# A change to a kernel

A Trainium2 kernel in Tile for eight cores. Each change is traced through the code before it is run; then its result is given, and at the end why.

## The inputs

From the reference program:

~~~python
D_MODEL = 1024
BATCH = 1
SEQ = 512
DEPTH = 2
CONV_WIDTH = D_MODEL
CONV_K = 3
HEAD_DIM = 64
V_HEAD_DIM = 2 * HEAD_DIM
N_DIFF_HEADS = D_MODEL // V_HEAD_DIM
QK_WIDTH = N_DIFF_HEADS * 2 * HEAD_DIM
ATTN_WIDTH = N_DIFF_HEADS * V_HEAD_DIM
ROT_DIM = HEAD_DIM // 4
ROPE_THETA = 500000.0
Q_BLOCK = 128
D_FF = ((8 * D_MODEL // 3 + 255) // 256) * 256
NORM_EPS = 1e-6
N_BRANCHES = 2
IN_WIDTH = 3 * CONV_WIDTH + 2 * QK_WIDTH + ATTN_WIDTH + N_BRANCHES * D_MODEL
kernel_name = "hybrid_gated_conv_diffattn_macaron_encoder"
_drawn_inputs = setup_float32
def setup_float32(seed: int = 0) -> dict:
    key = jax.random.key(0)
    ks = jax.random.split(key, 14)
    nrm = jax.random.normal
    D = D_MODEL
    return {
        "x": nrm(ks[0], (BATCH, SEQ, D), jnp.float32),
        "w_in": nrm(ks[1], (DEPTH, D, IN_WIDTH), jnp.float32) * D ** -0.5,
        "b_gate": nrm(ks[2], (DEPTH, N_BRANCHES * D), jnp.float32) * 0.01,
        "conv_w": nrm(ks[3], (DEPTH, CONV_K, CONV_WIDTH), jnp.float32) * CONV_K ** -0.5,
        "w_conv_out": nrm(ks[4], (DEPTH, CONV_WIDTH, D), jnp.float32) * CONV_WIDTH ** -0.5,
        "w_attn_out": nrm(ks[5], (DEPTH, ATTN_WIDTH, D), jnp.float32) * ATTN_WIDTH ** -0.5,
        "lam_vec": nrm(ks[6], (DEPTH, 4, HEAD_DIM), jnp.float32) * 0.1,
        "subln_w": 1.0 + 0.02 * nrm(ks[7], (DEPTH, V_HEAD_DIM), jnp.float32),
        "w_o": nrm(ks[8], (DEPTH, D, D), jnp.float32) * D ** -0.5,
        "ffn1_w13": nrm(ks[9], (DEPTH, D, 2 * D_FF), jnp.float32) * D ** -0.5,
        "ffn1_w2": nrm(ks[10], (DEPTH, D_FF, D), jnp.float32) * D_FF ** -0.5,
        "ffn2_w13": nrm(ks[11], (DEPTH, D, 2 * D_FF), jnp.float32) * D ** -0.5,
        "ffn2_w2": nrm(ks[12], (DEPTH, D_FF, D), jnp.float32) * D_FF ** -0.5,
        "norm_w": 1.0 + 0.02 * nrm(ks[13], (DEPTH, 6, D), jnp.float32),
    }
def setup_float32(seed=0):
    import zlib
    import numpy as np
    out = dict(_drawn_inputs(seed))
    spreads = {}
    factors = {'b_gate': 8.0, 'subln_w': 3.994}
    for name, (base, spread) in spreads.items():
        noise = np.random.default_rng([zlib.crc32(name.encode()), seed]).standard_normal(out[name].shape)
        drawn = base * np.exp(spread * noise) if base else spread * noise
        out[name] = __import__('jax').numpy.asarray(drawn.astype(out[name].dtype))
    for name, factor in factors.items():
        out[name] = (out[name] * factor).astype(out[name].dtype)
    return out
def setup_inputs():
    return {k: jnp.asarray(v).astype(jnp.bfloat16) for k, v in setup_float32(0).items()}
~~~

## The kernel

This version passes the check below.

~~~python
import math
import ml_dtypes
import numpy as np
import concourse.bass as bass
from concourse import mybir
BF = mybir.dt.bfloat16
F32 = mybir.dt.float32
I32 = mybir.dt.int32
ALU = mybir.AluOpType
ACTF = mybir.ActivationFunctionType
AX = mybir.AxisListType
SEQ, D, DEPTH, NK = 512, 1024, 2, 8
DFF, FS = 2816, 352
FBLK = [(0, 128), (128, 128), (256, 96)]
EPS = 1e-6
GROUPS = [list(range(8))]
MAGIC = 0x5F3759DF
def input_shard_spec():
    ax = ("core_a", "core_b", "hbm")
    return {
        "x": (None, ax, None),
        "conv_w": (None, None, ax),
        "ffn1_w2": (None, ax, None),
        "ffn2_w2": (None, ax, None),
    }
def _tables():
    pos = np.arange(SEQ, dtype=np.float32)
    inv = (500000.0 ** (-np.arange(0, 16, 2, dtype=np.float32) / 16)).astype(np.float32)
    ang = pos[:, None] * inv[None, :]
    cos, sin = np.cos(ang), np.sin(ang)
    order = np.arange(SEQ).reshape(8, 2, 32).transpose(1, 0, 2).reshape(-1)
    cos, sin = cos[order], sin[order]
    c = np.ones((128, SEQ), np.float32)
    s = np.zeros((128, SEQ), np.float32)
    perm = np.zeros((128, 128), np.float32)
    for g in (0, 64):
        for i in range(8):
            c[g + i] = c[g + 8 + i] = cos[:, i]
            s[g + i] = s[g + 8 + i] = sin[:, i]
            perm[g + 8 + i, g + i] = -1.0
            perm[g + i, g + 8 + i] = 1.0
    out = np.concatenate([np.eye(128, dtype=np.float32), perm, np.full((128, 128), 1.0 / 1024, np.float32), c, s], axis=1)
    return out.astype(ml_dtypes.bfloat16)
def kernel(tc, ins, outs):
    nc = tc.nc
    V, S, T, G, SY = nc.vector, nc.scalar, nc.tensor, nc.gpsimd, nc.sync
    out = outs[0]
    pid = SY.partition_id()
    table = nc.inline_tensor(_tables(), name="consts")
    from contextlib import ExitStack
    es = ExitStack()
    with es:
        cp = es.enter_context(tc.sbuf_pool(name="const", bufs=1))
        wp = es.enter_context(tc.sbuf_pool(name="weights", bufs=1))
        sp = es.enter_context(tc.sbuf_pool(name="work", bufs=2))
        hp = es.enter_context(tc.sbuf_pool(name="xch", bufs=1))
        pp = es.enter_context(tc.psum_pool(name="psum", bufs=1))
        xin = cp.tile([64, D], BF, name="xin")
        S.dma_start(out=xin[:], in_=ins["x"][0])
        con = cp.tile([128, 384], BF, name="con")
        S.dma_start(out=con[:], in_=table[:, 0:384])
        ident, perm, ones = con[:, 0:128], con[:, 128:256], con[:, 256:384]
        vecs = cp.tile([128, 128], BF, name="vecs")
        V.memset(vecs[:], 0.0)
        S.dma_start(out=vecs[0:96, :], in_=ins["norm_w"][:, :, :].rearrange("l i (c p) -> (l i c) p", p=128))
        S.dma_start(out=vecs[96:102, :], in_=ins["conv_w"][:, :, :].rearrange("l k p -> (l k) p"))
        S.dma_start(out=vecs[102:104, :], in_=ins["subln_w"][:, :])
        for l in range(DEPTH):
            SY.dma_start(out=vecs[104 + 2 * l:106 + 2 * l, :], in_=ins["b_gate"][l, bass.ds(pid * 256, 256)].rearrange("(g p) -> g p", p=128))
        lamv = cp.tile([128, DEPTH * 4 * 64], BF, name="lamv")
        tab = cp.tile([128, 2 * SEQ], BF, name="tab")
        tabc, tabs = tab[:, 0:SEQ], tab[:, SEQ:2 * SEQ]
        pending = []
        last_mm = [None]
        def queue(us, dst, src):
            pending.append((us, dst, src))
        def release(us):
            while us > 0 and pending:
                c, dst, src = pending.pop(0)
                d = SY.dma_start(out=dst, in_=src)
                if last_mm[0] is not None:
                    tc.add_manual_dep(d.ins, last_mm[0].ins.name, mybir.DependencyInfo(mybir.DependencyClass.Sync, mybir.DependencyReason.DATA), reason="pace weight loads")
                us -= c
        def mm(*args, **kw):
            last_mm[0] = T.matmul(*args, **kw)
        def load_ffn(nm, l):
            src = ins[nm + "_w13"]
            ws = []
            for kk in range(4):
                w = wp.tile([128, 2, 2, FS], BF, name="w13_%d" % kk, tag="w13_%d" % kk, bufs=2)
                for gu in range(2):
                    queue(0.55, w[:, :, gu, :], src[l, kk * 256:(kk + 1) * 256, bass.ds(pid * FS + gu * DFF, FS)].rearrange("(k p) n -> p k n", p=128))
                ws.append(w)
            w2 = wp.tile([128, 3, D], BF, name="w2", tag="w2", bufs=2)
            queue(1.6, w2[:, 0:2, :], ins[nm + "_w2"][l, 0:256, :].rearrange("(k p) n -> p k n", p=128))
            queue(0.6, w2[0:96, 2, :], ins[nm + "_w2"][l, 256:352, :])
            return ws, w2
        def load_z(l):
            wz = {}
            for s in (3, 4, 5, 1, 2, 6, 0):
                n = 256 if s == 6 else 128
                wz[s] = wp.tile([128, 8, n], BF, name="wz%d" % s, tag="wz%d" % s, bufs=1)
                queue(1.46, wz[s][:], ins["w_in"][l, :, bass.ds(pid * n + s * D, n)].rearrange("(k p) n -> p k n", p=128))
            return wz
        def load_wo(l):
            wo = []
            for nm in ("w_conv_out", "w_attn_out", "w_o"):
                w = wp.tile([128, 8, D], BF, name=nm, tag=nm, bufs=1)
                for q in range(4):
                    queue(1.6, w[:, q * 2:q * 2 + 2, :], ins[nm][l, q * 256:q * 256 + 256, :].rearrange("(k p) n -> p k n", p=128))
                wo.append(w)
            return wo
        hT = [hp.tile([128, 8, 8, 32], BF, name="hT%d" % h) for h in range(2)]
        rs = [hp.tile([128, 8, 8, 32], BF, name="rs%d" % h) for h in range(2)]
        pk = hp.tile([128, 8, 2, 3, 32], BF, name="pk")
        at = [hp.tile([128, 8, 32], BF, name="at%d" % h) for h in range(2)]
        fin = [hp.tile([128, 8, 256], BF, name="fin%d" % h) for h in range(2)]
        shared = [t[:] for t in (*hT, *rs, pk, *at, *fin)]
        n_x = 12 + 8 + 2 + 4 + 2
        cc = es.enter_context(tc.collective(replica_groups=GROUPS, shared_outs=shared, sems=n_x))
        slots = iter(cc.sems)
        def xchg(dst, src, **pat):
            s = next(slots)
            inc = cc.remote_dma_broadcast_einops(dst, src, remote_sem=s, **pat)
            cc.wait_inc(s, inc, acquire=[dst])
        def ps(tag, shape, dt=F32):
            return pp.tile(shape, dt, name="ps_" + tag, tag=tag, bufs={"mm": 3, "sc": 2, "rd": 1, "sm": 1, "tr": 1}[tag])
        lam_init = [0.8 - 0.6 * math.exp(-0.3 * l) for l in range(DEPTH)]
        def late_constants():
            S.dma_start(out=tab[:], in_=table[:, 384:384 + 2 * SEQ])
            S.dma_start(out=lamv[:], in_=ins["lam_vec"][:, :, :].rearrange("l a d -> (l a d)").partition_broadcast(128))
            lam_prod = cp.tile([128, DEPTH * 2, 64], F32, name="lam_prod")
            lv = lamv[:].rearrange("p (a b d) -> p a b d", b=2, d=64)
            G.tensor_tensor(lam_prod[:], lv[:, :, 0, :], lv[:, :, 1, :], op=ALU.mult)
            lam_s = cp.tile([128, DEPTH * 2], F32, name="lam_s")
            V.tensor_reduce(lam_s[:], lam_prod[:], axis=AX.X, op=ALU.add)
            lam_e = cp.tile([128, DEPTH * 2], F32, name="lam_e")
            S.activation(lam_e[:], lam_s[:], ACTF.Exp)
            lev = lam_e[:].rearrange("p (l b) -> p l b", b=2)
            V.tensor_tensor(neglam[:], lev[:, :, 1], lev[:, :, 0], op=ALU.subtract)
            for l in range(DEPTH):
                V.tensor_scalar(neglam[:, l:l + 1], neglam[:, l:l + 1], -lam_init[l], None, op0=ALU.add)
                V.tensor_scalar(subw[:, l:l + 1], cv[:, 102 + l:103 + l], 1.0 - lam_init[l], None, op0=ALU.mult)
        def nw(l, i, half):
            t = cvh if half else cv
            b = (l * 6 + i) * 8
            return t[:, b:b + 8].unsqueeze(2).to_broadcast([128, 8, 32])
        def rsqrt(v, shape):
            y = sp.tile([128] + shape, F32, name="rq_y", tag="rq_y%d" % shape[-1])
            t = sp.tile([128] + shape, F32, name="rq_t", tag="rq_t%d" % shape[-1])
            V.tensor_scalar(t[:].bitcast(I32), v[:].bitcast(I32), 1, None, op0=ALU.arith_shift_right)
            V.tensor_scalar(y[:].bitcast(I32), t[:].bitcast(I32), -1, MAGIC, op0=ALU.mult, op1=ALU.add)
            for _ in range(2):
                V.tensor_tensor(t[:], y[:], y[:], op=ALU.mult)
                V.scalar_tensor_tensor(t[:], t[:], -0.5, v[:], op0=ALU.mult, op1=ALU.mult)
                V.scalar_tensor_tensor(y[:], t[:], 1.5, y[:], op0=ALU.add, op1=ALU.mult)
            return y
        def ssq_mm(sq):
            p = ps("sm", [128, 32])
            for k in range(8):
                mm(p[:], ones, sq[:, k, :], start=(k == 0), stop=(k == 7))
            return p
        def rstd_of(p):
            v = sp.tile([128, 32], F32, name="rstd_v")
            V.tensor_scalar(v[:], p[:], EPS, None, op0=ALU.add)
            return rsqrt(v, [32])
        def bc(y):
            return y[:].unsqueeze(1).to_broadcast([128, 8, 32])
        class Stream:
            def __init__(self, gen):
                self.gen, self.at, self.done, self.join, self.extra = gen, 0.0, False, None, 0.0
        streams = []
        clock = [0.0]
        def spawn(gen, front=True):
            st = Stream(gen)
            st.at = clock[0]
            streams.insert(len(streams) - 1, st) if front and streams else streams.append(st)
            return st
        def run():
            while streams:
                for st in streams:
                    if st.join is not None and st.join.done:
                        st.at = max(st.at, st.join.at + st.extra)
                        st.join = None
                live = [st for st in streams if st.join is None]
                ready = [st for st in live if st.at <= clock[0] + 1e-9]
                if not ready:
                    clock[0] = min(st.at for st in live)
                    continue
                st = ready[0]
                try:
                    k, a, *more = next(st.gen)
                except StopIteration:
                    st.done = True
                    st.at = clock[0]
                    streams.remove(st)
                    continue
                if k == "pe":
                    clock[0] += a
                elif k == "w":
                    st.at = clock[0] + a
                else:
                    st.join, st.extra = a, more[0] if more else 0.0
        def pre_norm(h, l, i):
            sq = sp.tile([128, 8, 32], BF, name="sq")
            S.activation(sq[:], xT[h][:], ACTF.Square)
            xw = sp.tile([128, 8, 32], F32, name="xw")
            V.tensor_tensor(xw[:], xT[h][:], nw(l, i, False), op=ALU.mult)
            yield "w", 0.55
            p = ssq_mm(sq)
            yield "pe", 0.2
            r = rstd_of(p)
            hs = sp.tile([128, 8, 32], BF, name="hs")
            V.tensor_tensor(hs[:], xw[:], bc(r), op=ALU.mult)
            xchg(hT[h][:].rearrange("p r k t -> p r (k t)"), hs[:].rearrange("p k t -> p (k t)"), repeat="R p f -> S p R f")
            yield "w", 4.0
        def post_norm(h, f, l, i, half, last=False):
            sq = sp.tile([128, 8, 32], BF, name="sq")
            S.activation(sq[:], f, ACTF.Square)
            fw = sp.tile([128, 8, 32], F32, name="fw")
            V.tensor_tensor(fw[:], f, nw(l, i, half), op=ALU.mult)
            yield "w", 0.55
            p = ssq_mm(sq)
            yield "pe", 0.2
            r = rstd_of(p)
            t = sp.tile([128, 8, 32], F32, name="pt")
            V.tensor_tensor(t[:], fw[:], bc(r), op=ALU.mult)
            if last:
                o = sp.tile([128, 8, 32], BF, name="xo")
                V.tensor_tensor(o[:], t[:], xT[h][:], op=ALU.add)
                xo[h] = o
            else:
                V.tensor_tensor(xT[h][:], t[:], xT[h][:], op=ALU.add)
            yield "w", 1.9
        def mvh(h, k):
            return hT[h][:, :, k, :]
        def as_rt(ap):
            return ap.rearrange("p (r t) -> p r t", t=32)
        def ffn(h, wts, rel=()):
            rel = list(rel)
            ws, w2 = wts
            acts = []
            for b, (o, m) in enumerate(FBLK):
                p = ps("mm", [128, 2, 256])
                for gu in range(2):
                    for k in range(8):
                        mm(as_rt(p[0:m, gu, :]), ws[k // 2][:, k % 2, gu, o:o + m], mvh(h, k), start=(k == 0), stop=(k == 7))
                    if rel:
                        release(rel.pop(0))
                    yield "pe", 1.05
                sg = sp.tile([128, 256], BF, name="sg")
                S.activation(sg[0:m, :], p[0:m, 0, :], ACTF.Silu)
                a = sp.tile([128, 256], BF, name="act%d" % b, tag="act%d" % b)
                V.tensor_tensor(a[0:m, :], sg[0:m, :], p[0:m, 1, :], op=ALU.mult)
                acts.append(a)
            sb = sp.tile([128, 8, 8, 32], BF, name="sb")
            for j in range(4):
                p = ps("mm", [128, 2, 256])
                for jj in range(2):
                    c = (2 * j + jj) * 128
                    for b, (o, m) in enumerate(FBLK):
                        mm(p[:, jj, :], w2[0:m, b, c:c + 128], acts[b][0:m, :], start=(b == 0), stop=(b == 2))
                dst = sb[:, :, 2 * j:2 * j + 2, :].rearrange("p s j t -> p j s t")
                src = p[:].rearrange("p j (s t) -> p j s t", t=32)
                if j % 2:
                    V.tensor_copy(dst, src)
                else:
                    S.copy(dst, src)
                if rel:
                    release(rel.pop(0))
                yield "pe", 0.8
            xchg(rs[h][:].rearrange("p r k t -> p r (k t)"), sb[:].rearrange("p s k t -> p s (k t)"), rearrange="R p S f -> S p R f")
        def ffn_chain(h, l, i, nxt):
            yield "w", 3.6
            f = ps("rd", [128, 8, 32])
            for r in range(8):
                mm(f[:].rearrange("p k t -> p (k t)"), ident, rs[h][:, r].rearrange("p k t -> p (k t)"), start=(r == 0), stop=(r == 7))
            yield "pe", 1.05
            last = nxt is None
            yield from post_norm(h, f[:], l, i, True, last=last)
            if not last:
                yield from pre_norm(h, *nxt)
                return
            pt = ps("tr", [128, 2, 128], BF)
            for k in range(8):
                T.transpose(pt[32 * (k // 2):32 * (k // 2) + 32, k % 2, :], xo[h][:, k, :], ident)
            fo = sp.tile([128, 256], BF, name="fo")
            V.tensor_copy(fo[:], pt[:].rearrange("p a b -> p (a b)"))
            xchg(fin[h][:], fo[:], repeat="R p f -> S p R f")
            yield "w", 3.0
            dst = out[0].rearrange("(r h t) (j c) -> h j t r c", h=2, t=32, c=256)
            for j in range(4):
                (SY if j % 2 else S).dma_start(out=dst[h, j], in_=fin[h][32 * j:32 * j + 32, :, :])
        def proj(h, w, p):
            for k in range(8):
                mm(as_rt(p), w[:, k, :], mvh(h, k), start=(k == 0), stop=(k == 7))
        def qkv(h, wz, st):
            p = ps("mm", [128, 2, 256])
            for i in range(2):
                proj(h, wz[3 + i], p[:, i, :])
                yield "pe", 1.05
            hs = slice(h * 256, h * 256 + 256)
            cs = []
            for i in range(2):
                sc = 0.125 if i == 0 else 1.0
                c = sp.tile([128, 256], BF, name="rc%d" % i)
                s = sp.tile([128, 256], BF, name="rs%d" % i, tag="rss%d" % i)
                V.scalar_tensor_tensor(c[:], p[:, i, :], sc, tabc[:, hs], op0=ALU.mult, op1=ALU.mult)
                V.scalar_tensor_tensor(s[:], p[:, i, :], sc, tabs[:, hs], op0=ALU.mult, op1=ALU.mult)
                cs.append((c, s))
            p3 = ps("mm", [128, 256])
            proj(h, wz[5], p3[:])
            yield "pe", 1.05
            vT = sp.tile([128, 256], BF, name="vT")
            S.copy(vT[:], p3[:])
            spawn(qkv_tail(h, hs, cs, vT, st))
        def qkv_tail(h, hs, cs, vT, st):
            yield "w", 1.0
            p2 = ps("sc", [128, 2, 256])
            for i in range(2):
                mm(p2[:, i, :], ident, cs[i][0][:], start=True, stop=False)
                mm(p2[:, i, :], perm, cs[i][1][:], start=False, stop=True)
            S.copy(st["q"][h][:], p2[:, 0, :])
            S.copy(st["k"][:, hs], p2[:, 1, :])
            pt = ps("tr", [128, 2, 128], BF)
            for i in range(2):
                T.transpose(pt[:, i, :], vT[:, i * 128:i * 128 + 128], ident)
            V.tensor_copy(st["v"][:, 2 * h:2 * h + 2, :], pt[:])
            yield "pe", 0.65
            yield "w", 0.9
        def rest(h, wz, st, l, rel=()):
            rel = list(rel)
            def tick():
                if rel:
                    release(rel.pop(0))
                return "pe", 1.05
            p = ps("mm", [128, 2, 256])
            proj(h, wz[2], p[:, 1, :])
            yield tick()
            hc = sp.tile([128, 256], BF, name="hc")
            S.copy(hc[:], p[:, 1, :])
            proj(h, wz[1], p[:, 0, :])
            yield tick()
            V.tensor_tensor(st["u"][:, 1:513].rearrange("p (r h t) -> p h r t", h=2, t=32)[:, h], as_rt(p[:, 0, :]), as_rt(hc[:]), op=ALU.mult)
            p = ps("mm", [128, 256])
            proj(h, wz[0], p[:])
            yield tick()
            S.copy(st["bg"][:].rearrange("p (r h t) -> p h r t", h=2, t=32)[:, h], as_rt(p[:]))
            p = ps("mm", [128, 2, 256])
            for g in range(2):
                proj(h, wz[6][:, :, g * 128:g * 128 + 128], p[:, g, :])
                yield tick()
                th = sp.tile([128, 256], BF, name="th")
                S.activation(th[:], p[:, g, :], ACTF.Tanh, bias=cvh[:, 104 + 2 * l + g:105 + 2 * l + g], scale=0.5)
                G.tensor_scalar(st["pks"][:, :, h, 1 + g, :], as_rt(th[:]), 0.5, 0.5, op0=ALU.mult, op1=ALU.add)
        def conv(st, l):
            u = st["u"]
            cw = lambda j: cv[:, 96 + l * 3 + j:97 + l * 3 + j]
            a = sp.tile([128, 512], F32, name="cva", bufs=1)
            S.activation(a[:], u[:, 0:512], ACTF.Copy, scale=cw(0))
            V.scalar_tensor_tensor(a[:], u[:, 1:513], cw(1), a[:], op0=ALU.mult, op1=ALU.add)
            yield "w", 1.2
            V.scalar_tensor_tensor(a[:], u[:, 2:514], cw(2), a[:], op0=ALU.mult, op1=ALU.add)
            n = lambda ap: ap.rearrange("p (r h t) -> p r h t", h=2, t=32)
            for h in range(2):
                G.tensor_tensor(st["pks"][:, :, h, 0, :], n(a[:])[:, :, h], n(st["bg"][:])[:, :, h], op=ALU.mult)
            xchg(pk[:].rearrange("p r h g t -> p r (h g t)"), st["pks"][:].rearrange("p r h g t -> p r (h g t)"), rearrange="R p S f -> S p R f")
            yield "w", 5.0
        def gate(h, br):
            return pk[:, 4 * br:4 * br + 4, h, 1:3, :]
        def conv_out(w, st):
            p = ps("mm", [128, 8, 2, 32])
            for j in range(8):
                for k in range(8):
                    mm(p[:, j], w[:, k, j * 128:(j + 1) * 128], pk[:, k, :, 0, :], start=(k == 0), stop=(k == 7))
                if j % 4 == 3:
                    yield "pe", 1.05
            for h in range(2):
                V.tensor_tensor(st["yc"][:, :, h].rearrange("p (r g) t -> p r g t", g=2), p[:, :, h].rearrange("p (r g) t -> p r g t", g=2), gate(h, 0), op=ALU.mult)
        def attn_qt(h, qt, st, l, ah):
            nm = sp.tile([128, 2], F32, name="nm")
            pb = sp.tile([128, 2, 512], BF, name="pb")
            sc = []
            for c in range(2):
                s = ps("sc", [128, 512])
                mm(s[:], st["q"][h][64 * c:64 * c + 64, qt * 128:qt * 128 + 128], st["k"][64 * c:64 * c + 64, :], start=True, stop=True)
                sc.append(s)
            yield "pe", 0.3
            for c in range(2):
                V.tensor_reduce(nm[:, c:c + 1], sc[c][:], axis=AX.X, op=ALU.max, negate=True)
                S.activation(pb[:, c, :], sc[c][:], ACTF.Exp, bias=nm[:, c:c + 1], scale=1.0, accum_out=ah["s"][:, qt, c:c + 1])
            yield "w", 2.6
            r = sp.tile([128, 1], F32, name="r")
            V.reciprocal(r[:], ah["s"][:, qt, 1:2])
            V.scalar_tensor_tensor(r[:], r[:], neglam[:, l:l + 1], ah["s"][:, qt, 0:1], op0=ALU.mult, op1=ALU.mult)
            a = sp.tile([128, 512], BF, name="a")
            V.scalar_tensor_tensor(a[:], pb[:, 1, :], r[:], pb[:, 0, :], op0=ALU.mult, op1=ALU.add)
            yield "w", 1.1
            pt = ps("tr", [128, 4, 128], BF)
            for k in range(4):
                T.transpose(pt[:, k, :], a[:, k * 128:(k + 1) * 128], ident)
            aT = sp.tile([128, 4, 128], BF, name="aT")
            S.copy(aT[:], pt[:])
            yield "pe", 0.3
            yield "w", 0.7
            for k in range(4):
                mm(ah["o"][:, qt, :], aT[:, k, :], st["v"][:, k, :], start=(k == 0), stop=(k == 3))
            yield "pe", 0.3
            junk = sp.tile([128, 128], BF, name="junk")
            S.activation(junk[:], ah["o"][:, qt, :], ACTF.Square, accum_out=ah["ss"][:, qt:qt + 1])
            yield "w", 0.4
        def attn_half(h, st, l, wo, qdone):
            yield "join", qdone, 0.9
            ah = {
                "s": sp.tile([128, 2, 2], F32, name="s0s"),
                "ss": sp.tile([128, 2], F32, name="ss"),
                "o": ps("rd", [128, 2, 128]),
            }
            q0 = spawn(attn_qt(h, 0, st, l, ah))
            yield "w", 1.5
            q1 = spawn(attn_qt(h, 1, st, l, ah))
            yield "join", q0
            yield "join", q1, 0.3
            e = sp.tile([128, 2], F32, name="e")
            V.scalar_tensor_tensor(e[:], ah["s"][:, :, 0], EPS * 128, ah["s"][:, :, 0], op0=ALU.mult, op1=ALU.mult)
            v = sp.tile([128, 2], F32, name="vv")
            V.tensor_tensor(v[:], e[:], ah["ss"][:], op=ALU.add)
            V.tensor_scalar(v[:], v[:], 1.0 / 128, None, op0=ALU.mult)
            y = rsqrt(v, [2])
            on = sp.tile([128, 2, 128], BF, name="on")
            for qt in range(2):
                V.tensor_scalar(on[:, qt, :], ah["o"][:, qt, :], y[:, qt:qt + 1], None, op0=ALU.mult)
            yield "w", 1.4
            asnd = sp.tile([128, 256], BF, name="asnd")
            pt = ps("tr", [128, 2, 128], BF)
            for qt in range(2):
                T.transpose(pt[:, qt, :], on[:, qt, :], ident)
            V.tensor_scalar(as_rt(asnd[:]), pt[:].rearrange("p a (r t) -> p (a r) t", t=32), subw[:, l:l + 1], None, op0=ALU.mult)
            xchg(at[h][:], as_rt(asnd[:]), rearrange="R p S f -> S p R f")
            yield "w", 2.6
        def mix_chain(h, st, l, wo, a_done, c_done):
            yield "join", a_done
            yield "join", c_done
            p = ps("rd", [128, 8, 32])
            for j in range(8):
                for k in range(8):
                    mm(p[:, j], wo[1][:, k, j * 128:(j + 1) * 128], at[h][:, k, :], start=(k == 0), stop=(k == 7))
            yield "pe", 1.6
            t = sp.tile([128, 8, 32], F32, name="ya")
            V.tensor_tensor(t[:].rearrange("p (r g) t -> p r g t", g=2), p[:].rearrange("p (r g) t -> p r g t", g=2), gate(h, 1), op=ALU.mult)
            y = sp.tile([128, 8, 32], BF, name="yy")
            V.tensor_tensor(y[:], t[:], st["yc"][:, :, h], op=ALU.add)
            yield "w", 1.0
            p = ps("rd", [128, 8, 32])
            for j in range(8):
                for k in range(8):
                    mm(p[:, j], wo[2][:, k, j * 128:(j + 1) * 128], y[:, k, :], start=(k == 0), stop=(k == 7))
            yield "pe", 1.6
            yield from post_norm(h, p[:], l, 3, False)
            yield from pre_norm(h, l, 4)
        xT = [cp.tile([128, 8, 32], F32, name="xT%d" % h) for h in range(2)]
        xo = [None, None]
        neglam = cp.tile([128, DEPTH], F32, name="neglam")
        subw = cp.tile([128, DEPTH], F32, name="subw")
        cv = cp.tile([128, 128], F32, name="cv")
        cvh = cp.tile([128, 128], F32, name="cvh")
        def program():
            wf1 = load_ffn("ffn1", 0)
            release(4.0)
            px = ps("tr", [128, 8, 64], BF)
            for k in range(8):
                T.transpose(px[:, k, :], xin[:, k * 128:(k + 1) * 128], ident[0:64, 0:64])
            for h in range(2):
                V.tensor_copy(xT[h][:], px[:, :, h * 32:h * 32 + 32])
            pv = ps("tr", [128, 128], BF)
            T.transpose(pv[:], vecs[:], ident)
            V.tensor_copy(cv[:], pv[:])
            V.tensor_scalar(cvh[:], cv[:], 0.5, None, op0=ALU.mult)
            g = [spawn(pre_norm(h, 0, 0)) for h in range(2)]
            yield "join", g[0]
            release(4.0)
            late_constants()
            wz = load_z(0)
            for l in range(DEPTH):
                last = l == DEPTH - 1
                yield "join", g[0]
                yield from ffn(0, wf1, rel=[1.4] * 6)
                c0 = spawn(ffn_chain(0, l, 1, (l, 2)))
                wo = load_wo(l)
                yield "join", g[1]
                yield from ffn(1, wf1, rel=[0, 1.4, 1.4, 1.4, 1.4, 1.4])
                c1 = spawn(ffn_chain(1, l, 1, (l, 2)))
                wf2 = load_ffn("ffn2", l)
                st = {
                    "q": [sp.tile([128, 256], BF, name="q%d" % h, tag="q%d" % h, bufs=1) for h in range(2)],
                    "k": sp.tile([128, 512], BF, name="kT", bufs=1),
                    "v": sp.tile([128, 4, 128], BF, name="vv_", bufs=1),
                    "u": sp.tile([128, 514], BF, name="u", bufs=1),
                    "bg": sp.tile([128, 512], BF, name="bg", bufs=1),
                    "pks": sp.tile([128, 8, 2, 3, 32], BF, name="pks", bufs=1),
                    "yc": sp.tile([128, 8, 2, 32], F32, name="yc", bufs=1),
                }
                G.memset(st["u"][:, 0:1], 0.0)
                G.memset(st["u"][:, 513:514], 0.0)
                yield "join", c0
                yield from qkv(0, wz, st)
                yield from rest(0, wz, st, l, rel=[1.5] * 5)
                yield "join", c1
                release(3.0)
                yield from qkv(1, wz, st)
                qd = streams[-2]
                a0 = spawn(attn_half(0, st, l, wo, qd))
                a1 = spawn(attn_half(1, st, l, wo, a0))
                yield from rest(1, wz, st, l, rel=[1.5] * 5)
                cs = spawn(conv(st, l))
                yield "join", cs
                release(10.0)
                co = spawn(conv_out(wo[0], st))
                m0 = spawn(mix_chain(0, st, l, wo, a0, co))
                m1 = spawn(mix_chain(1, st, l, wo, a1, co))
                yield "join", m0
                release(20.0)
                if not last:
                    wf1n = load_ffn("ffn1", l + 1)
                    wz = load_z(l + 1)
                yield from ffn(0, wf2, rel=[1.4] * 6)
                c0 = spawn(ffn_chain(0, l, 5, None if last else (l + 1, 0)))
                yield "join", m1
                yield from ffn(1, wf2, rel=[0, 1.4, 1.4, 1.4, 1.4, 1.4])
                c1 = spawn(ffn_chain(1, l, 5, None if last else (l + 1, 0)))
                g = [c0, c1]
                if not last:
                    wf1 = wf1n
        E = mybir.EngineType
        with tc.manual_schedule(engines={E.PE, E.DVE, E.Activation, E.Pool, E.SP}):
            streams.append(Stream(program()))
            run()
~~~

## The check

Each version is built for the chip and then run in the instruction-level simulator with its race detector on. The run must end, and the outputs must be finite and agree with the reference within bounds. A version can fail by a data race, a semaphore race, a deadlock, NaN or inf, wrong values, a read of memory that it has not written, or a refusal by the build. The simulator fills memory that was never written with NaN and refuses most reads of bytes that still belong to an earlier tile. Tile gives a tile its slot at its first write; tiles of one tag take their slots in the order in which the code first writes them, while other ready work may be reordered; a deadlock over slots is found when the kernel is built.

## Change 1, to the kernel above

~~~diff
--- before.py
+++ after.py
@@ -14,7 +14,7 @@
 FBLK = [(0, 128), (128, 128), (256, 96)]
 EPS = 1e-6
 GROUPS = [list(range(8))]
-MAGIC = 0x5F3759DF
+CLAMP = 43.0
 def input_shard_spec():
     ax = ("core_a", "core_b", "hbm")
     return {
@@ -145,32 +145,35 @@
             t = cvh if half else cv
             b = (l * 6 + i) * 8
             return t[:, b:b + 8].unsqueeze(2).to_broadcast([128, 8, 32])
-        def rsqrt(v, shape):
-            y = sp.tile([128] + shape, F32, name="rq_y", tag="rq_y%d" % shape[-1])
-            t = sp.tile([128] + shape, F32, name="rq_t", tag="rq_t%d" % shape[-1])
-            V.tensor_scalar(t[:].bitcast(I32), v[:].bitcast(I32), 1, None, op0=ALU.arith_shift_right)
-            V.tensor_scalar(y[:].bitcast(I32), t[:].bitcast(I32), -1, MAGIC, op0=ALU.mult, op1=ALU.add)
-            for _ in range(2):
-                V.tensor_tensor(t[:], y[:], y[:], op=ALU.mult)
-                V.scalar_tensor_tensor(t[:], t[:], -0.5, v[:], op0=ALU.mult, op1=ALU.mult)
-                V.scalar_tensor_tensor(y[:], t[:], 1.5, y[:], op0=ALU.add, op1=ALU.mult)
-            return y
+        def sigmoid(dst, src, m, bias=None):
+            n = src.shape[-1]
+            z = sp.tile([128, n], F32, name="sgz", tag="sgz%d" % n)
+            S.activation(z[0:m, :], src, ACTF.Relu, bias=(k_clamp if bias is None else bias)[0:m], scale=1.0)
+            S.activation(z[0:m, :], z[0:m, :], ACTF.Exp, bias=k_clamp[0:m], scale=-1.0)
+            S.activation(z[0:m, :], z[0:m, :], ACTF.Ln, bias=k_one[0:m], scale=1.0)
+            S.activation(dst, z[0:m, :], ACTF.Exp, bias=k_zero[0:m], scale=-1.0)
+        def rsqrt(out, v, eps, scale=1.0):
+            S.activation(out, v, ACTF.Ln, bias=eps, scale=scale)
+            S.activation(out, out, ACTF.Exp, bias=k_zero, scale=-0.5)
         def ssq_mm(sq):
-            p = ps("sm", [128, 32])
+            p = ps("tr", [128, 32])
             for k in range(8):
                 mm(p[:], ones, sq[:, k, :], start=(k == 0), stop=(k == 7))
-            return p
+            return rstd_of(p)
         def rstd_of(p):
             v = sp.tile([128, 32], F32, name="rstd_v")
-            V.tensor_scalar(v[:], p[:], EPS, None, op0=ALU.add)
-            return rsqrt(v, [32])
+            rsqrt(v[:], p[:], k_eps)
+            return v
         def bc(y):
             return y[:].unsqueeze(1).to_broadcast([128, 8, 32])
         class Stream:
             def __init__(self, gen):
-                self.gen, self.at, self.done, self.join, self.extra = gen, 0.0, False, None, 0.0
+                self.gen, self.at, self.done, self.join, self.extra, self.want = gen, 0.0, False, None, 0.0, None
         streams = []
         clock = [0.0]
+        avail = {"sc": 2, "rd": 1}
+        def free(tag, n=1):
+            avail[tag] += n
         def spawn(gen, front=True):
             st = Stream(gen)
             st.at = clock[0]
@@ -182,7 +185,11 @@
                     if st.join is not None and st.join.done:
                         st.at = max(st.at, st.join.at + st.extra)
                         st.join = None
-                live = [st for st in streams if st.join is None]
+                    elif st.want is not None and avail[st.want[0]] >= st.want[1]:
+                        avail[st.want[0]] -= st.want[1]
+                        st.at = max(st.at, clock[0])
+                        st.want = None
+                live = [st for st in streams if st.join is None and st.want is None]
                 ready = [st for st in live if st.at <= clock[0] + 1e-9]
                 if not ready:
                     clock[0] = min(st.at for st in live)
@@ -199,6 +206,8 @@
                     clock[0] += a
                 elif k == "w":
                     st.at = clock[0] + a
+                elif k == "acq":
+                    st.want = (a, more[0] if more else 1)
                 else:
                     st.join, st.extra = a, more[0] if more else 0.0
         def pre_norm(h, l, i):
@@ -207,9 +216,8 @@
             xw = sp.tile([128, 8, 32], F32, name="xw")
             V.tensor_tensor(xw[:], xT[h][:], nw(l, i, False), op=ALU.mult)
             yield "w", 0.55
-            p = ssq_mm(sq)
+            r = ssq_mm(sq)
             yield "pe", 0.2
-            r = rstd_of(p)
             hs = sp.tile([128, 8, 32], BF, name="hs")
             V.tensor_tensor(hs[:], xw[:], bc(r), op=ALU.mult)
             xchg(hT[h][:].rearrange("p r k t -> p r (k t)"), hs[:].rearrange("p k t -> p (k t)"), repeat="R p f -> S p R f")
@@ -219,10 +227,10 @@
             S.activation(sq[:], f, ACTF.Square)
             fw = sp.tile([128, 8, 32], F32, name="fw")
             V.tensor_tensor(fw[:], f, nw(l, i, half), op=ALU.mult)
+            free("rd")
             yield "w", 0.55
-            p = ssq_mm(sq)
+            r = ssq_mm(sq)
             yield "pe", 0.2
-            r = rstd_of(p)
             t = sp.tile([128, 8, 32], F32, name="pt")
             V.tensor_tensor(t[:], fw[:], bc(r), op=ALU.mult)
             if last:
@@ -248,30 +256,48 @@
                     if rel:
                         release(rel.pop(0))
                     yield "pe", 1.05
-                sg = sp.tile([128, 256], BF, name="sg")
-                S.activation(sg[0:m, :], p[0:m, 0, :], ACTF.Silu)
+                sg = sp.tile([128, 256], F32, name="sg")
+                sigmoid(sg[0:m, :], p[0:m, 0, :], m)
                 a = sp.tile([128, 256], BF, name="act%d" % b, tag="act%d" % b)
+                V.tensor_tensor(sg[0:m, :], sg[0:m, :], p[0:m, 0, :], op=ALU.mult)
                 V.tensor_tensor(a[0:m, :], sg[0:m, :], p[0:m, 1, :], op=ALU.mult)
                 acts.append(a)
             sb = sp.tile([128, 8, 8, 32], BF, name="sb")
-            for j in range(4):
-                p = ps("mm", [128, 2, 256])
+            def w2_part(p, j, bs):
                 for jj in range(2):
                     c = (2 * j + jj) * 128
-                    for b, (o, m) in enumerate(FBLK):
-                        mm(p[:, jj, :], w2[0:m, b, c:c + 128], acts[b][0:m, :], start=(b == 0), stop=(b == 2))
+                    for b in bs:
+                        m = FBLK[b][1]
+                        mm(p[:, jj, :], w2[0:m, b, c:c + 128], acts[b][0:m, :], start=(b == 0 and jj == 0), stop=(b == 2 and jj == 1))
+            def w2_out(p, j):
                 dst = sb[:, :, 2 * j:2 * j + 2, :].rearrange("p s j t -> p j s t")
                 src = p[:].rearrange("p j (s t) -> p j s t", t=32)
                 if j % 2:
                     V.tensor_copy(dst, src)
                 else:
                     S.copy(dst, src)
+            early = []
+            for j in range(2):
+                early.append(ps("mm", [128, 2, 256]))
+                w2_part(early[j], j, (0, 1))
+                if rel:
+                    release(rel.pop(0))
+                yield "pe", 0.53
+            for j in range(2):
+                w2_part(early[j], j, (2,))
+                w2_out(early[j], j)
+                yield "pe", 0.27
+            for j in range(2, 4):
+                p = ps("mm", [128, 2, 256])
+                w2_part(p, j, (0, 1, 2))
+                w2_out(p, j)
                 if rel:
                     release(rel.pop(0))
                 yield "pe", 0.8
             xchg(rs[h][:].rearrange("p r k t -> p r (k t)"), sb[:].rearrange("p s k t -> p s (k t)"), rearrange="R p S f -> S p R f")
         def ffn_chain(h, l, i, nxt):
             yield "w", 3.6
+            yield "acq", "rd"
             f = ps("rd", [128, 8, 32])
             for r in range(8):
                 mm(f[:].rearrange("p k t -> p (k t)"), ident, rs[h][:, r].rearrange("p k t -> p (k t)"), start=(r == 0), stop=(r == 7))
@@ -316,12 +342,14 @@
             spawn(qkv_tail(h, hs, cs, vT, st))
         def qkv_tail(h, hs, cs, vT, st):
             yield "w", 1.0
+            yield "acq", "sc"
             p2 = ps("sc", [128, 2, 256])
             for i in range(2):
                 mm(p2[:, i, :], ident, cs[i][0][:], start=True, stop=False)
                 mm(p2[:, i, :], perm, cs[i][1][:], start=False, stop=True)
             S.copy(st["q"][h][:], p2[:, 0, :])
             S.copy(st["k"][:, hs], p2[:, 1, :])
+            free("sc")
             pt = ps("tr", [128, 2, 128], BF)
             for i in range(2):
                 T.transpose(pt[:, i, :], vT[:, i * 128:i * 128 + 128], ident)
@@ -351,8 +379,8 @@
                 proj(h, wz[6][:, :, g * 128:g * 128 + 128], p[:, g, :])
                 yield tick()
                 th = sp.tile([128, 256], BF, name="th")
-                S.activation(th[:], p[:, g, :], ACTF.Tanh, bias=cvh[:, 104 + 2 * l + g:105 + 2 * l + g], scale=0.5)
-                G.tensor_scalar(st["pks"][:, :, h, 1 + g, :], as_rt(th[:]), 0.5, 0.5, op0=ALU.mult, op1=ALU.add)
+                sigmoid(th[:], p[:, g, :], 128, bias=gb[:, 2 * l + g:2 * l + g + 1])
+                G.tensor_copy(st["pks"][:, :, h, 1 + g, :], as_rt(th[:]))
         def conv(st, l):
             u = st["u"]
             cw = lambda j: cv[:, 96 + l * 3 + j:97 + l * 3 + j]
@@ -381,6 +409,7 @@
             nm = sp.tile([128, 2], F32, name="nm")
             pb = sp.tile([128, 2, 512], BF, name="pb")
             sc = []
+            yield "acq", "sc", 2
             for c in range(2):
                 s = ps("sc", [128, 512])
                 mm(s[:], st["q"][h][64 * c:64 * c + 64, qt * 128:qt * 128 + 128], st["k"][64 * c:64 * c + 64, :], start=True, stop=True)
@@ -388,8 +417,10 @@
             yield "pe", 0.3
             for c in range(2):
                 V.tensor_reduce(nm[:, c:c + 1], sc[c][:], axis=AX.X, op=ALU.max, negate=True)
+                yield "w", 0.8
                 S.activation(pb[:, c, :], sc[c][:], ACTF.Exp, bias=nm[:, c:c + 1], scale=1.0, accum_out=ah["s"][:, qt, c:c + 1])
-            yield "w", 2.6
+                free("sc")
+            yield "w", 0.9
             r = sp.tile([128, 1], F32, name="r")
             V.reciprocal(r[:], ah["s"][:, qt, 1:2])
             V.scalar_tensor_tensor(r[:], r[:], neglam[:, l:l + 1], ah["s"][:, qt, 0:1], op0=ALU.mult, op1=ALU.mult)
@@ -414,10 +445,9 @@
             ah = {
                 "s": sp.tile([128, 2, 2], F32, name="s0s"),
                 "ss": sp.tile([128, 2], F32, name="ss"),
-                "o": ps("rd", [128, 2, 128]),
+                "o": st["o"][:, 2 * h:2 * h + 2, :],
             }
             q0 = spawn(attn_qt(h, 0, st, l, ah))
-            yield "w", 1.5
             q1 = spawn(attn_qt(h, 1, st, l, ah))
             yield "join", q0
             yield "join", q1, 0.3
@@ -425,8 +455,8 @@
             V.scalar_tensor_tensor(e[:], ah["s"][:, :, 0], EPS * 128, ah["s"][:, :, 0], op0=ALU.mult, op1=ALU.mult)
             v = sp.tile([128, 2], F32, name="vv")
             V.tensor_tensor(v[:], e[:], ah["ss"][:], op=ALU.add)
-            V.tensor_scalar(v[:], v[:], 1.0 / 128, None, op0=ALU.mult)
-            y = rsqrt(v, [2])
+            y = sp.tile([128, 2], F32, name="oy")
+            rsqrt(y[:], v[:], k_zero, scale=1.0 / 128)
             on = sp.tile([128, 2, 128], BF, name="on")
             for qt in range(2):
                 V.tensor_scalar(on[:, qt, :], ah["o"][:, qt, :], y[:, qt:qt + 1], None, op0=ALU.mult)
@@ -441,6 +471,7 @@
         def mix_chain(h, st, l, wo, a_done, c_done):
             yield "join", a_done
             yield "join", c_done
+            yield "acq", "rd"
             p = ps("rd", [128, 8, 32])
             for j in range(8):
                 for k in range(8):
@@ -448,9 +479,11 @@
             yield "pe", 1.6
             t = sp.tile([128, 8, 32], F32, name="ya")
             V.tensor_tensor(t[:].rearrange("p (r g) t -> p r g t", g=2), p[:].rearrange("p (r g) t -> p r g t", g=2), gate(h, 1), op=ALU.mult)
+            free("rd")
             y = sp.tile([128, 8, 32], BF, name="yy")
             V.tensor_tensor(y[:], t[:], st["yc"][:, :, h], op=ALU.add)
             yield "w", 1.0
+            yield "acq", "rd"
             p = ps("rd", [128, 8, 32])
             for j in range(8):
                 for k in range(8):
@@ -464,6 +497,11 @@
         subw = cp.tile([128, DEPTH], F32, name="subw")
         cv = cp.tile([128, 128], F32, name="cv")
         cvh = cp.tile([128, 128], F32, name="cvh")
+        gb = cp.tile([128, 4], F32, name="gb")
+        kb = cp.tile([128, 4], F32, name="kb")
+        for j, val in enumerate((EPS, CLAMP, 1.0, 0.0)):
+            V.memset(kb[:, j:j + 1], val)
+        k_eps, k_clamp, k_one, k_zero = (kb[:, j:j + 1] for j in range(4))
         def program():
             wf1 = load_ffn("ffn1", 0)
             release(4.0)
@@ -476,6 +514,7 @@
             T.transpose(pv[:], vecs[:], ident)
             V.tensor_copy(cv[:], pv[:])
             V.tensor_scalar(cvh[:], cv[:], 0.5, None, op0=ALU.mult)
+            V.tensor_scalar(gb[:], cv[:, 104:108], CLAMP, None, op0=ALU.add)
             g = [spawn(pre_norm(h, 0, 0)) for h in range(2)]
             yield "join", g[0]
             release(4.0)
@@ -498,6 +537,7 @@
                     "u": sp.tile([128, 514], BF, name="u", bufs=1),
                     "bg": sp.tile([128, 512], BF, name="bg", bufs=1),
                     "pks": sp.tile([128, 8, 2, 3, 32], BF, name="pks", bufs=1),
+                    "o": ps("sm", [128, 4, 128]),
                     "yc": sp.tile([128, 8, 2, 32], F32, name="yc", bufs=1),
                 }
                 G.memset(st["u"][:, 0:1], 0.0)
~~~

### Trace

1. Hunks in order.
 - `MAGIC` becomes `CLAMP = 43.0`.
 - The DVE `rsqrt` becomes two ACT activations. A `sigmoid` is added, with tag `sgz256`.
 - `ssq_mm` moves from PSUM tag "sm" to "tr" and returns the rstd.
 - `Stream.want`, `avail` and `free` are added, with "acq" in `run`.
 - `pre_norm` and `post_norm` take `r` before the pe yield, and `post_norm` frees "rd".
 - `ffn`: `sg` is F32, and the w2 loop is split into early and late parts with new start/stop flags.
 - `ffn_chain`, `qkv_tail`, `attn_qt` and `mix_chain` acquire and free.
 - Gates use `sigmoid` with `gb`. The attention output moves from "rd" to `st["o"]`, tag "sm".
 - `kb` and `gb` are new constants.

2. New names: who writes them first?
 - `kb` gets four `V.memset` columns (EPS, 43, 1, 0) before `run()`.
 - `gb` is written from `cv[:, 104:108]` right after `cv`, before any spawn. Those columns are vecs rows 104..107, loaded for l=0 and l=1.
 - The gate reads column `2*l+g`, 0..3, inside [128,4].
 - `k_clamp[0:m]` with m=96 gives [96,1], matching `z[0:m, :]`.
 - `free`, `avail` and the `k_*` names are all bound before the generators run. No use of `MAGIC` or the old `rsqrt` signature remains.

3. Is the sigmoid arithmetic right?
 - z = relu(x+43), then exp(43-z) = exp(-max(x,-43)), at most about 4.7e18, which is finite.
 - Then ln(1+e) and exp(-that) give 1/(1+e^-x).
 - For large x the exponential falls to 0 and the result is 1.
 - With the gate bias, z = relu(x+b+43), so the result is sigmoid(x+b). The old 0.5·tanh(0.5x+0.5b)+0.5 is the same function.
 - Rounding at 43 costs a few 1e-6. For SiLU, `sg` is multiplied by `p[0:m, 0, :]` and then by `p[0:m, 1, :]`; each DVE instruction has one PSUM input.

4. Is the rsqrt right?
 - exp(-0.5·ln(v+eps)) with `k_eps` as a [128,1] pointer bias gives the rstd.
 - In `attn_half`, `scale=1.0 / 128` replaces the removed multiply, and EPS·128·s0² is still added in `e`.
 - Inputs are positive sums of squares, so Ln meets no zero. The Exp is in place on one F32 tile, and both ops are on ACT, whose semaphores Tile generates.

5. Is the w2 accumulation right when start covers only jj=0?
 - `p` is [128,2,256] F32, 2048 bytes, exactly one bank.
 - Early j=0, part (0,1): jj=0,b=0 has start=True and clears the bank's bits, then writes columns 0..255. jj=0,b=1 adds.
 - jj=1,b=0 has start=False and finds bits clear on columns 256..511, so it overwrites. jj=1,b=1 adds.
 - Later part (2,): jj=0 adds, jj=1 adds with stop.
 - The Trainium skill's PSUM page gives this very idiom: first_mm only on the first matmul in the bank, with later groups on disjoint columns overwriting. The b=2 contraction uses 96 partitions but still writes all 128 output partitions.
 - Columns of jj=0 are never stopped by their own matmul. That page says last_mm has no effect on hardware and that the bits alone decide, so the data is right.

6. Can "mm" (3 slots) jam?
 - Allocations in one `ffn` run p0, p1, p2, early0, early1, q2, q3.
 - early0 waits for p0's readers (Relu and two DVE multiplies), all traced before it. early1 waits for p1 likewise, and q2 for p2, whose readers are also traced before early0.
 - q3 needs early0's slot, and `w2_out(early[0], 0)` is traced before q2.
 - Could another stream take "mm" across the yields 0.53 and 0.27? Only `conv_out` uses it; `m0` joins `co`, and the program joins `m0` before `ffn(0, wf2)`. That leaves one user at a time.
 - `rel` holds six entries and the gate/up loop pops six, so the moved pops do nothing.

7. "tr" has one slot; does any holder yield between first write and last reader?
 - `ssq_mm` traces eight matmuls and the Ln read with no yield between them.
 - `attn_qt` copies `aT` before its yield; `qkv_tail` copies before its yield; `attn_half` scales `pt` at once; the final transposes copy at once. None does.

8. "rd", one slot with `avail` 1.
 - `ffn_chain` acquires, and `post_norm` frees after both the Square and the `fw` read of `f`, its last uses.
 - `mix_chain` acquires, frees after `t`, acquires again, and `post_norm` frees. Every `post_norm` caller holds one.
 - Holders reach their free through timed yields only, so none waits on another acquire.

9. "sc", two slots.
 - The tail takes 1 and frees it after both copies. `attn_qt` takes 2 and frees one after each Exp is traced.
 - q0 is inserted before q1 in `streams`, so it takes both. q1 then waits until avail is 2 again, after q0's second Exp.
 - Could `live` be empty in `min(...)`? A stream holding slots waits only at timed yields, so it stays in `live`, and with no slots held a `want` is granted before `live` is built; so no.
 - `qd = streams[-2]` is still the tail of h=1: `qkv` ends without a yield after its spawn, and `spawn` inserts just before the program.

10. `st["o"]`, [128,4,128] F32, 2048 bytes, one bank in tag "sm". Banks total 3+2+1+1+1 = 8.
 - Do groups overlap? Each qt's four matmuls are traced without a yield, so one group is open at a time. A later start clears bits of earlier columns, not their data.
 - The ACT Square and DVE reads share the bank with later PE writes. Tile orders same-bank pairs within a tensor, so no collision follows.
 - Half 1 writes columns 2..3 only after `a1` joins `a0`. Layer 1's tile is first written after layer 0's attention is fully traced.

11. SBUF pool rotation, two slots.
 - `rstd_v` now lives across the 0.2 yield. At most two norm chains are alive at once (c0 with m1, or the new c0 with the old c1), since `m0` or g[0] is joined first.
 - `xw` and `fw` already span longer.
 - `sgz256` is consumed without a yield. `nm` and `pb` serve q0 and q1 only. Growth is about 3 KiB; the large weight tiles sum to about 100 KB.

12. Does any remote write lose its order?
 - The count is unchanged: `n_x` is 28 and no `xchg` is added.
 - `rs` is still sent after `sb`, which depends on every `hT` read of that half.
 - `hT` is rewritten after `mix_chain`, which needs `at` and `pk` from all cores; those sends follow every projection of the receiving half.
 - `queue` and `release` calls sit in the program stream in the same order, so weights are traced before their readers.

13. Forecast. No fault was found. The riskiest new access is the jj=1, b=0 matmul without start into a bank opened by jj=0. It is closed by `start=(b == 0 and jj == 0)`, whose clear covers the whole bank. The residual risk is a builder or simulator rule on unstopped columns that the Trainium skill does not state. The version is expected to pass.

Verdict before the run: it passes the check (chance of passing: 86 in 100).

### Result

The version passed the check.

## Why change 1 passed

A near version deadlocked:

~~~text
concourse.bass_interp.DeadlockException: Deadlock detected!
Tile ps_sc_1131 (needed by I-1132, InstMatmult from kernel.py::85) is waiting for a slot of tag 'sc' of pool 'psum' (bufs=2); all of that tag's slots are held by ps_sc_1053, ps_sc_1129.
If the tiles on a line above must be live at the same time, raise bufs= for their tag or give some of them another tag.
Core 0, ins I-1135, InstMatmult from kernel.py::85 deadlocked waiting for instruction I-1132, InstMatmult from kernel.py::85 to start in instruction I-1135
Core 0, ins I-1136, InstMatmult from kernel.py::85 deadlocked waiting for instruction I-1135, InstMatmult from kernel.py::85 to start in instruction I-1136
[cut]
~~~

From that version to this one (the hunks that bear on the fault; 7 others are left out):

~~~diff
--- before.py
+++ after.py
@@ -169,7 +169,10 @@
         class Stream:
             def __init__(self, gen):
-                self.gen, self.at, self.done, self.join, self.extra = gen, 0.0, False, None, 0.0
+                self.gen, self.at, self.done, self.join, self.extra, self.want = gen, 0.0, False, None, 0.0, None
         streams = []
         clock = [0.0]
+        avail = {"sc": 2, "rd": 1}
+        def free(tag, n=1):
+            avail[tag] += n
         def spawn(gen, front=True):
             st = Stream(gen)
@@ -183,5 +186,9 @@
                         st.at = max(st.at, st.join.at + st.extra)
                         st.join = None
-                live = [st for st in streams if st.join is None]
+                    elif st.want is not None and avail[st.want[0]] >= st.want[1]:
+                        avail[st.want[0]] -= st.want[1]
+                        st.at = max(st.at, clock[0])
+                        st.want = None
+                live = [st for st in streams if st.join is None and st.want is None]
                 ready = [st for st in live if st.at <= clock[0] + 1e-9]
                 if not ready:
@@ -200,4 +207,6 @@
                 elif k == "w":
                     st.at = clock[0] + a
+                elif k == "acq":
+                    st.want = (a, more[0] if more else 1)
                 else:
                     st.join, st.extra = a, more[0] if more else 0.0
@@ -261,5 +269,5 @@
                     for b in bs:
                         m = FBLK[b][1]
-                        mm(p[:, jj, :], w2[0:m, b, c:c + 128], acts[b][0:m, :], start=(b == 0), stop=(b == 2))
+                        mm(p[:, jj, :], w2[0:m, b, c:c + 128], acts[b][0:m, :], start=(b == 0 and jj == 0), stop=(b == 2 and jj == 1))
             def w2_out(p, j):
                 dst = sb[:, :, 2 * j:2 * j + 2, :].rearrange("p s j t -> p j s t")
@@ -334,4 +343,5 @@
         def qkv_tail(h, hs, cs, vT, st):
             yield "w", 1.0
+            yield "acq", "sc"
             p2 = ps("sc", [128, 2, 256])
             for i in range(2):
@@ -340,4 +350,5 @@
             S.copy(st["q"][h][:], p2[:, 0, :])
             S.copy(st["k"][:, hs], p2[:, 1, :])
+            free("sc")
             pt = ps("tr", [128, 2, 128], BF)
             for i in range(2):
@@ -399,4 +410,5 @@
             pb = sp.tile([128, 2, 512], BF, name="pb")
             sc = []
+            yield "acq", "sc", 2
             for c in range(2):
                 s = ps("sc", [128, 512])
@@ -408,4 +420,5 @@
                 yield "w", 0.8
                 S.activation(pb[:, c, :], sc[c][:], ACTF.Exp, bias=nm[:, c:c + 1], scale=1.0, accum_out=ah["s"][:, qt, c:c + 1])
+                free("sc")
             yield "w", 0.9
             r = sp.tile([128, 1], F32, name="r")
@@ -433,8 +446,7 @@
                 "s": sp.tile([128, 2, 2], F32, name="s0s"),
                 "ss": sp.tile([128, 2], F32, name="ss"),
-                "o": ps("rd", [128, 2, 128]),
+                "o": st["o"][:, 2 * h:2 * h + 2, :],
             }
             q0 = spawn(attn_qt(h, 0, st, l, ah))
-            yield "w", 1.5
             q1 = spawn(attn_qt(h, 1, st, l, ah))
             yield "join", q0
~~~

The tightest place is tag "sc", with two slots, in `attn_qt`. Each score tile stays live until its own Exp, and `yield "w", 0.8` between each reduction and its Exp lets other streams be traced in between.

In the near version q1 started after `yield "w", 1.5`, while q0's second Exp came at least 0.3 + 0.8 + 0.8 = 1.9 after its matmuls. So q1's first tile (likely ps_sc_1129) took the slot freed by q0's first Exp. Its second, ps_sc_1131, needed the slot of ps_sc_1053, likely q0's second tile, whose Exp was traced only later. The message names the slot holders, not the streams.

The deciding rule, from the code and message: under the manual schedule the reuse of a slot is safe when its last reader is traced before the first write that reuses it.

`yield "acq", "sc", 2` now holds q1 back until `avail["sc"]` is 2, and each `free("sc")` follows its Exp, so both readers are already traced. The original kernel needed no such count: both reductions and both Exps were traced without a yield, and q1 came 1.5 later.

The flag line also matters: with `start=(b == 0)`, the jj=1 start would clear the bank's bits and the late b=2 matmul would overwrite jj=0's partial sum. That fault is not run; the deadlock came first.

On a chip. No chip run of this version is shown, and a pass in the simulator leaves that open.

The trace in hindsight. Step 9 decided it: q0 takes both "sc" slots, and q1 waits for 2 until after q0's second Exp. Step 5 closed the other real risk, the split accumulation, by the PSUM page's rule for bits over a whole bank. The recounts agree: 28 exchanges, 8 banks, 2048 bytes for each one-bank tile, and 100352 bytes for the weight tiles, which is step 11's "about 100 KB". The pass settles step 13's doubt about unstopped columns for the builder and simulator only.

To carry over. When yields are inserted between a PSUM tile's readers in interleaved streams, check for each tag that the last reader of every held slot is traced before the next first write that needs it, with a count acquired and freed at those points.
